# A change to a kernel

A Trainium2 kernel in Tile. Each change is traced through the code before it is run; then its result is given, and at the end why.

## The inputs

From the reference program:

~~~python
D_MODEL = 1024
BATCH = 1
SEQ = 256
DEPTH = 2
D_MIX = D_MODEL
HEAD_DIM = 64
N_Q_HEADS = 8
N_KV_HEADS = 2
GQA_GROUP = N_Q_HEADS // N_KV_HEADS
D_ATTN = N_Q_HEADS * HEAD_DIM
D_KV = N_KV_HEADS * HEAD_DIM
WINDOW = 128
ATT_BLOCK = 128
N_BUCKETS = 32
MAX_DISTANCE = 128
D_CONV = D_MIX // 4
CONV_WIDTH = 3
D_SGU = D_MIX // 4
SGU_GROUPS = 4
SGU_GROUP_DIM = D_SGU // SGU_GROUPS
SGU_CHUNK = 128
IN_SPLITS = (D_ATTN, D_KV, D_KV, D_CONV, D_CONV, D_CONV, D_SGU, D_SGU)
D_IN = D_ATTN + 2 * D_KV + 3 * D_CONV + 2 * D_SGU
PEER_HEADS = 8
PEER_TOPK = 16
N_KEYS = 128
N_EXPERTS = N_KEYS * N_KEYS
PEER_QDIM = 256
PEER_HALF = PEER_QDIM // 2
PEER_TOKEN_BLOCK = 128
EPS = 1e-6
NEG_INF = -1e30
kernel_name = "hybrid_conv_swa_sgu_peer_adaln"
_drawn_inputs = setup_inputs
def setup_inputs(seed: int = 0) -> dict:
    key = jax.random.key(seed)
    ks = jax.random.split(key, 20)
    f32 = jnp.float32
    nrm = lambda k, shape, s: jax.random.normal(k, shape, f32) * s
    return {
        "x": nrm(ks[0], (BATCH, SEQ, D_MODEL), 1.0),
        "c": nrm(ks[1], (BATCH, D_MODEL), 1.0),
        "rel_bias": nrm(ks[2], (N_BUCKETS, N_Q_HEADS), 0.5),
        "w_ada": nrm(ks[3], (DEPTH, D_MODEL, 6 * D_MODEL), 0.5 * D_MODEL ** -0.5),
        "b_ada": nrm(ks[4], (DEPTH, 6 * D_MODEL), 0.02),
        "norm1_g": 1.0 + nrm(ks[5], (DEPTH, D_MODEL), 0.02),
        "norm2_g": 1.0 + nrm(ks[6], (DEPTH, D_MODEL), 0.02),
        "w_in": nrm(ks[7], (DEPTH, D_MODEL, D_IN), D_MODEL ** -0.5),
        "q_norm_g": 1.0 + nrm(ks[8], (DEPTH, HEAD_DIM), 0.02),
        "k_norm_g": 1.0 + nrm(ks[9], (DEPTH, HEAD_DIM), 0.02),
        "attn_sink": nrm(ks[10], (DEPTH, N_Q_HEADS), 0.5),
        "conv_w": nrm(ks[11], (DEPTH, CONV_WIDTH, D_CONV), CONV_WIDTH ** -0.5),
        "sgu_w": nrm(ks[12], (DEPTH, SGU_GROUPS, SGU_CHUNK, SGU_CHUNK), SGU_CHUNK ** -0.5),
        "sgu_b": 1.0 + nrm(ks[13], (DEPTH, SGU_GROUPS, SGU_CHUNK), 0.02),
        "out_norm_g": 1.0 + nrm(ks[14], (DEPTH, D_MIX), 0.02),
        "w_out": nrm(ks[15], (DEPTH, D_MIX, D_MODEL), D_MIX ** -0.5),
        "peer_wq": nrm(ks[16], (DEPTH, D_MODEL, PEER_HEADS * PEER_QDIM), D_MODEL ** -0.5),
        "peer_sub_keys": nrm(ks[17], (DEPTH, PEER_HEADS, 2, N_KEYS, PEER_HALF), PEER_HALF ** -0.5),
        "peer_down": nrm(ks[18], (DEPTH, N_EXPERTS, D_MODEL), D_MODEL ** -0.5),
        "peer_up": nrm(ks[19], (DEPTH, N_EXPERTS, D_MODEL), 0.5 * PEER_HEADS ** -0.5),
    }
def setup_inputs(seed=0):
    import zlib
    import numpy as np
    out = dict(_drawn_inputs(seed))
    spreads = {}
    factors = {'norm1_g': 5.384,
     'norm2_g': 8.0,
     'q_norm_g': 8.0,
     'k_norm_g': 8.0,
     'attn_sink': 8.0,
     'sgu_b': 8.0,
     'out_norm_g': 6.218}
    for name, (base, spread) in spreads.items():
        noise = np.random.default_rng([zlib.crc32(name.encode()), seed]).standard_normal(out[name].shape)
        drawn = base * np.exp(spread * noise) if base else spread * noise
        out[name] = __import__('jax').numpy.asarray(drawn.astype(out[name].dtype))
    for name, factor in factors.items():
        out[name] = (out[name] * factor).astype(out[name].dtype)
    return out
~~~

## The kernel

This version passes the check below. Parts that the changes do not touch are left out, as marked.

~~~python
from collections import deque
from contextlib import ExitStack
import concourse.bass as bass
import concourse.tile as tile
from concourse import mybir
from concourse._compat import with_exitstack
from concourse.masks import make_identity
F32 = mybir.dt.float32
F32R = mybir.dt.float32r
F16 = mybir.dt.float16
U32 = mybir.dt.uint32
AF = mybir.ActivationFunctionType
OP = mybir.AluOpType
AX = mybir.AxisListType
P = 128
DEPTH = 2
S = 256
DC = 8
D = 1024
# ... lines 20 to 29 left out
IN_ORDER = ('q0', 'q1', 'kv', 'sv', 'cc', 'ch', 'cb', 'su')
WHOLE_IN = ((0, 1, 2, 3, 4, 5, 6, 7, 8, 9, 10, 11, 12, 13, 14, 15), (0, 1))
WHOLE_PQ = (0, 1)
WHOLE_OUT = ((4, 5), ())
OUT_ORDER = ((4, 5, 1, 0, 2, 6, 7, 3), (4, 5, 0, 3, 2, 1, 6, 7))
PLAN0 = ((5, 'qk_sums'), (7, 'k_norm lg01'), (8, 'exp sm01'), (9, 'v_tok lg00 sm00'), (10, 'lg10 lg11'), (11, 'pt01 pt00 cz'), (12, 'sm11 inv0 sm10 sg'), (13, 'pt10 pt11 pv0 inv1 ao0'), (14, 'cy as0 gs4 pv1 an0'), (15, 'gn4 mix'), (16, 'ao1 as1 sqrt'), (18, 'an1'), (19, 'gs6'), (20, 'gn6'))
# ... lines 36 to 42 stand in the diff
WHERE_LAG = 3
SETS_LAG = 6
SETS_KNOWN = 22
D_FIRST = 8
DOT_SLOW = 0.3
DOT_RATE = (0.85, 0.92)
# ... lines 49 to 55 stand in the diff
ASIDES_AT = ((20,) * 6 + tuple(range(46, 125, 5)), (20,) * 6 + (60, 72))
ASIDES_UP = (4, 100)
F_FIRST = 4
F_LAST = 124
FOLD_LAG = 4
FILL = 1.5
FILL_DOWN = (2.2, 2.1)
FIRST = 6
# ... lines 64 to 70 stand in the diff
    assert off == n and len(out) <= 3
# ... lines 72 to 78 stand in the diff
    work = ctx.enter_context(tc.tile_pool(name="work", bufs=1))
    rest_of = ctx.enter_context(tc.tile_pool(name="rest", bufs=1))
    psum = ctx.enter_context(tc.tile_pool(name="psum", bufs=1, space=bass.MemoryType.PSUM))
    dram = ctx.enter_context(tc.tile_pool(name="dram", bufs=1, space=bass.MemoryType.DRAM))
    ident = consts.tile([P, P], F32, name="ident")
# ... lines 84 to 91 left out
    nc.vector.scalar_tensor_tensor(centre, bdiag, -1.0 / 64, ident, op0=OP.mult, op1=OP.add)
# ... lines 93 to 110 left out
    pairs = rest_of.tile([P, 2, S - min(DENSE)], F32, name="pairs")
    fold = [rest_of.tile([P, S - t], F32, name=f"fold{n}") for n, t in enumerate(DENSE)]
    for n, t in enumerate(DENSE):
        for off, m in token_sets(S - t):
            nc.vector.tensor_reduce(fold[n][:, off:off + m], ident.rearrange("p (g n) -> p n g", n=m), op=OP.add,
                                    axis=AX.X)
    pair_in = [dram.tile([S - t, 2, P], F32, name=f"pair_in{n}") for n, t in enumerate(DENSE)]
    dot_in = [dram.tile([S - t, D], F32, name=f"dot_in{n}") for n, t in enumerate(DENSE)]
    x_dram = dram.tile([P, DC * S], F32, name="x_dram")
    def region(at, *shape):
        n = 1
        for s in shape:
            n *= s
        v = flat[:, at:at + n]
        if len(shape) == 2:
            v = v.rearrange("p (a b) -> p a b", b=shape[1])
        elif len(shape) == 3:
            v = v.rearrange("p (a b c) -> p a b c", b=shape[1], c=shape[2])
        return v
    X = region(56 * S, DC, S)
# ... lines 131 to 133 left out
    R_HF = region(104 * S, DC, S)
# ... lines 135 to 148 left out
    R_PT = region(76 * S, 6, 4 * P)
    R_VN = region(88 * S, 2, 256)
    R_MX = region(92 * S, 2, S)
    R_H = region(37 * S, DC, S)
    R_QT = region(64 * S, 16, S)
# ... lines 154 to 161 stand in the diff
    R_OH = region(104 * S, 4, S).rearrange("p a b -> p (a b)").bitcast(F16).rearrange(
        "p (h i k) -> p h i k", h=8, i=16)
    R_TE = region(64 * S, 16, S).rearrange("p a b -> p (a b)").bitcast(F16).rearrange(
        "p (b h j i k) -> p b h j i k", b=2, h=8, j=2, i=16)
    R_TS = region(112 * S, 2, 8 * 32)
# ... lines 167 to 169 left out
    jobs = deque()
    ready = deque()
# ... lines 172 to 178 left out
    scale_at = rest_of.tile([P, DC], F32, name="scale_at")
    nc.vector.tensor_scalar(scale_at, vec[:, 0, V_ADA + SC1:V_ADA + SC1 + DC], 1.0, None, op0=OP.add)
    for half in range(2):
        ps = psum.tile([P, 512], F32, name="g", tag="g", bufs=2)
        nc.tensor.matmul(ps, ones[0:1, 0:1].to_broadcast([1, P]), R_C[:, half * 512:(half + 1) * 512],
# ... lines 184 to 189 stand in the diff
        unit = []
        last = []
        open = {}
        seq = []
        later = []
        aside = 0
        asides = deque()
        limits = []
        starts = []
        ring = []
    def dma_ahead(upto):
# ... lines 201 to 207 stand in the diff
                if half == 0:
                    Src.open[unit] = stream.tile([P, 2, D], F32, name="raw", tag="raw", bufs=UNITS)
                raw = Src.open[unit][:, half, :]
            if kind == "pair":
                pass
            elif len(src.shape) == 3 and kind in ("whole", "second"):
                raw_to = Src.open[unit]
                if kind == "second":
# ... lines 216 to 218 left out
            else:
                nc.sync.dma_start(raw, src)
            raws[Src.loaded] = raw
            Src.loaded += 1
    fills = deque(), deque()
    def run_fill(budget):
        Src.credit = min(budget, Src.credit + budget)
        while (fills[0] or fills[1]) and Src.credit > 0:
            cost, fn = (fills[1] or fills[0]).popleft()
            fn()
            Src.credit -= cost
    def ada_chunk(layer, col, raw):
        nc.vector.scalar_tensor_tensor(raw, raw, 1.0, cact, op0=OP.mult, op1=OP.mult,
                                            accum_out=mods[layer][:, col:col + 1])
# ... lines 233 to 236 left out
    def ada_end(layer, col, n):
        if (col + 1) % n == 0:
            lo = col + 1 - n
            m = mods[layer][:, lo:lo + n]
            if n == 1 and SC1 <= lo < SC1 + 8:
                nc.vector.tensor_scalar(m, m, scale_at[:, lo - SC1:lo - SC1 + 1],
                                        vec[:, layer, V_N1 + lo - SC1:V_N1 + lo - SC1 + 1], op0=OP.add, op1=OP.mult)
                return
            nc.vector.tensor_add(m, m, vec[:, layer, V_ADA + lo:V_ADA + lo + n])
            if lo // 8 in (SC1 // 8, SC2 // 8):
                at = lo % 8 + (V_N1 if lo // 8 == SC1 // 8 else V_N2)
                nc.vector.scalar_tensor_tensor(m, m, 1.0, vec[:, layer, at:at + n], op0=OP.add, op1=OP.mult)
# ... lines 249 to 251 left out
    def load_more(k):
        while Src.loaded < min([len(Src.seq)] + Src.limits) and (
                Src.unit[Src.loaded] is None or before(Src.loaded) <= Src.ring[k + 1] - 2):
            dma_ahead(Src.loaded + 1)
    def cast_step(late=None):
# ... lines 257 to 260 left out
        while Src.later and before(Src.later[0][0]) <= Src.ring[k + 1] - 1 - QUEUE_LAG:
            nc.scalar.dma_start(*Src.later.pop(0)[1:])
        kind, _, arg = Src.seq[k]
        raw = raws.pop(k)
        Src.cast += 1
        if kind == "aside":
            Src.asides.append((k, lambda: ada_chunk(arg[0], arg[1], raw)))
        elif kind == "ada":
            ada_chunk(arg[0], arg[1], raw)
        elif kind == "first":
            pass
# ... lines 272 to 279 stand in the diff
                else:
                    nc.vector.scalar_tensor_tensor(lo, raw, arg, hi.bitcast(F32), op0=OP.mult,
                                                   op1=OP.subtract)
            with tc.high_priority(offset=AHEAD):
                if arg is None:
                    nc.scalar.copy(hi, raw)
                else:
                    nc.scalar.activation(hi, raw, AF.Copy, scale=arg)
                if late is None:
                    low()
                else:
                    late.append(low)
            ready.append((hi, lo))
        load_more(k)
        return True
    def run_aside(least=4):
        if Src.asides and Src.asides[0][0] <= Src.cast - least:
            Src.asides.popleft()[1]()
    def run_late(late):
        while late:
            late.pop(0)()
    def next_chunk(ahead=2, late=None):
        while len(ready) < 1 + ahead and cast_step(late):
            pass
        return ready.popleft()
    def ada(layer, groups, kind="ada"):
        return [(kind, w_ada[layer, p], (layer, p)) for g in groups for p in range(8 * g, 8 * g + 8)]
    def mix(a, b, first=0, last=None):
        last = len(a) if last is None else last
# ... lines 309 to 315 left out
    def mats(src, layer, n, kind="mat"):
        return [(kind, src[layer, p], None) for p in range(n)]
    seq = []
    for layer in range(DEPTH):
# ... lines 320 to 330 left out
        dn, un = ([("pair", None, None) if n % 2 else ("second" if n % 4 == 0 else "whole", w[layer, n // 2], None)
                   for n in range(128)] for w in (down, up))
        for n, at in enumerate(AHEAD_AT):
            c = AHEAD_FIRST + n
            dn[c] = ("early", down[layer, c // 2, :, c % 2, :], region(at * S, D))
        aside = ada(1, [0, 1, 2, 3, 4] if layer + 1 < DEPTH else [5], "aside")
        for n, at in reversed(tuple(enumerate(ASIDES_AT[layer]))):
            dn.insert(at, aside[n])
        if layer + 1 < DEPTH:
            un = mix(un, aside[len(ASIDES_AT[layer]):], *ASIDES_UP)
        Src.starts.append(len(seq))
        seq += dn + un
    Src.seq = seq
    for t in seq:
        Src.ring.append(Src.ring[-1] + was if Src.ring else 0)
        was = t[0] not in ("early", "aside", "first")
    Src.ring.append(Src.ring[-1] + was)
    for n, t in enumerate(seq):
        if t[0] in ("early", "aside", "first"):
# ... lines 350 to 359 left out
    def products(dst, w, cols, k, start, stop, **kw):
        hi, lo = w
        if lo is None:
            nc.tensor.matmul(dst, hi[:, cols], k[0], start=start, stop=stop, **kw)
            return
        nc.tensor.matmul(dst, hi[:, cols], k[0], start=start, stop=False, **kw)
        nc.tensor.matmul(dst, lo[:, cols], k[0], start=False, stop=False, **kw)
        nc.tensor.matmul(dst, hi[:, cols], k[1], start=False, stop=stop, **kw)
    def part(w, whole, d):
        return (whole[:, d, :],) if w[1] is None else (hh[:, 0, d, :S], hh[:, 1, d, :S])
# ... lines 370 to 373 left out
    def bank(tag, bufs):
        return psum.tile([P, 512], F32, name=tag, tag=tag, bufs=bufs)
    def rstd(dst, ss, n):
        nc.scalar.activation(dst, ss, AF.Sqrt, scale=1.0 / n, bias=eps)
# ... lines 378 to 384 left out
    def preload(func, after):
        nc.scalar.activation(spare, after, func, scale=0.0, bias=eps)
    def updates(acc, mod, g):
        return [lambda d=d: nc.vector.scalar_tensor_tensor(
            X[:, d, :], acc[d // 2][:, (d % 2) * S:(d % 2 + 1) * S], mod[:, g + d:g + d + 1], X[:, d, :],
            op0=OP.mult, op1=OP.add) for d in range(DC)]
# ... lines 391 to 394 left out
    def inv_rms(ss):
        r = work.tile([P, 2], F32, name="rn", tag="rn", bufs=2)
        rstd(r, ss[:, :2], D)
        return spread(r)[:, :S]
    def scaled(dst, mod, sc, sh, rs, d):
        nc.vector.scalar_tensor_tensor(R_H[:, d, :], X[:, d, :], mod[:, sc + d:sc + d + 1], rs,
                                       op0=OP.mult, op1=OP.mult)
        nc.scalar.activation(dst, R_H[:, d, :], AF.Identity, bias=mod[:, sh + d:sh + d + 1])
    def first_norm():
# ... lines 404 to 408 left out
        def step(d):
            for _ in range(3):
                cast_step()
            scaled(R_HF[:, d, :], mods[0], SC1, SH1, rs, d)
        return step
    def bridge(layer, sc, sh, update, late):
        mod = mods[layer]
        w = [next_chunk(ahead=0)[0] for _ in range(2)]
        ps = [bank("ch", 2) for _ in range(2)]
# ... lines 418 to 430 left out
        for d in range(DC):
            update[d]()
        for d in range(DC):
            nc.scalar.activation(R_U[:, d, :S], X[:, d, :], AF.Copy, scale=mod[:, sc + d:sc + d + 1])
# ... lines 435 to 440 left out
        run_late(late)
# ... lines 442 to 445 left out
        r = work.tile([P, 2], F32, name="rn", tag="rn", bufs=2)
        rstd(r, ss[:, :2], D)
# ... lines 448 to 451 left out
        shift = work.tile([P, 2], F32, name="shift", tag="shift", bufs=2)
# ... lines 453 to 459 left out
        def scale(d):
# ... lines 461 to 466 left out
        def second_pair(dst):
            w = [next_chunk(ahead=0), next_chunk(ahead=0)]
            scale(0)
            make(0)
            make(1)
            for d in range(DC):
                if d % 2 == 0 and d + 2 < DC:
                    scale(d + 2)
                    make(d + 2)
                    make(d + 3)
                if d == 4:
                    cast_step(late)
# ... lines 479 to 482 left out
            run_late(late)
# ... lines 484 to 491 left out
    def tables(layer, after=None):
        if after is not None:
# ... lines 494 to 496 left out
        q.dma_start(R_BIAS, rel_bias)
        q.dma_start(R_SW, sgu_w[layer])
        q.dma_start(R_SB, sgu_b[layer])
        return lambda: tables_rest(layer)
    def tables_rest(layer):
# ... lines 502 to 504 left out
        qg = work.tile([P, 1], F32, name="qg", tag="qg", bufs=1)
        nc.vector.tensor_scalar(qg, vec[:, layer, V_QG:V_QG + 1], 0.125, None, op0=OP.mult)
        return qg
# ... lines 508 to 512 left out
    def mixing(layer, qg, update=None, late=None):
        mod = mods[layer]
        def first_q(y, shift):
            b = work.tile([P, 2], F32, name="sq", tag="sq", bufs=1)
            nc.vector.tensor_scalar(b, shift, qg, None, op0=OP.mult)
            for j in range(2):
                nc.scalar.activation(R_P[:, j, :], y[:, j, :], AF.Identity, scale=qg, bias=b[:, j:j + 1])
                nc.scalar.activation(R_SQ[:, j, :], y[:, j, :], AF.Square, bias=shift[:, j:j + 1])
        def evac(n, ps):
            pair = GROUPS.index(IN_ORDER[n])
            if pair < 2:
                nc.scalar.activation(R_P[:, 2 * pair:2 * pair + 2, :].rearrange("p a b -> p (a b)"), ps,
                                     AF.Copy, scale=qg)
                nc.scalar.activation(R_SQ[:, 2 * pair:2 * pair + 2, :].rearrange("p a b -> p (a b)"), ps,
                                     AF.Square)
            else:
                nc.scalar.activation(R_P[:, 2 * pair:2 * pair + 2, :].rearrange("p a b -> p (a b)"), ps,
                                     AF.Copy)
                if pair == 2:
                    nc.scalar.activation(R_SQ[:, 4, :], ps[:, :S], AF.Square)
        rq = work.tile([P, 20], F32, name="rq", tag="rq", bufs=1)
        def qk_sums():
            ss = bank("g", 2)
            for b in range(2):
                for c in range(5):
                    at = (b * 4 + c) * 2 if c < 4 else 16 + 2 * b
                    nc.tensor.matmul(ss[:, at:at + 2], R_SQ[:, c, b * P:(b + 1) * P], bdiag[:, 0:128:64],
                                     start=True, stop=True)
            rstd(rq, ss[:, :20], 64)
        def k_norm():
# ... lines 543 to 548 left out
            nc.vector.scalar_tensor_tensor(R_KN[:, 0, :], R_P[:, 4, :], vec[:, layer, V_KG:V_KG + 1],
                                           ps[:, :S], op0=OP.mult, op1=OP.mult)
# ... lines 551 to 556 left out
        ms = [work.tile([P, 4, 8], F32, name=f"m{b}", tag=f"m{b}", bufs=1) for b in range(2)]
        sink = vec[:, layer, V_SINK:V_SINK + 8]
        def logits(b, kv):
            w = P if b == 0 else S
            per = 512 // w
            rows = slice(64 * kv, 64 * kv + 64)
            for c0 in range(0, 4, per):
                ps = bank("acc", 4)
                for c in range(c0, c0 + per):
                    nc.tensor.matmul(ps[:, (c - c0) * w:(c - c0 + 1) * w],
                                     R_P[rows, c, b * P:(b + 1) * P], R_KN[rows, 0, :w],
                                     start=True, stop=True)
                for c in range(c0, c0 + per):
                    h, at = 4 * kv + c, (b * 4 + c) * 2 + kv
                    nc.vector.scalar_tensor_tensor(ls[b][:, h, :], ps[:, (c - c0) * w:(c - c0 + 1) * w],
                                                   rq[:, at:at + 1], R_BIAS[:, h, S - w:],
                                                   op0=OP.mult, op1=OP.add)
        def softmax(b, kv):
            m, hs = ms[b], slice(4 * kv, 4 * kv + 4)
            nc.vector.tensor_reduce(m[:, 0, hs], ls[b][:, hs, :], op=OP.max, axis=AX.X)
            nc.vector.tensor_tensor(m[:, 0, hs], m[:, 0, hs], sink[:, hs], op=OP.max)
            nc.vector.tensor_scalar(m[:, 1, hs], m[:, 0, hs], -1.0, None, op0=OP.mult)
            nc.vector.tensor_sub(m[:, 2, hs], sink[:, hs], m[:, 0, hs])
            for h in range(4 * kv, 4 * kv + 4):
                nc.scalar.activation(ls[b][:, h, :], ls[b][:, h, :], AF.Exp, bias=m[:, 1, h:h + 1],
                                     accum_out=m[:, 3, h:h + 1])
# ... lines 583 to 585 left out
        def p_trans(b, kv):
            for sb in range(b + 1):
# ... lines 588 to 591 left out
                at = kv if b == 0 else 2 + 2 * sb + kv
                nc.scalar.copy(R_PT[:, at, :], ps)
        pvs = {}
        def pv(b, kv):
            if kv == 0:
                pvs[b] = bank("acc", 4)
            rows = slice(64 * kv, 64 * kv + 64)
            for sb in range(b + 1):
                at = kv if b == 0 else 2 + 2 * sb + kv
# ... lines 601 to 624 left out
        def whole_norm(chunks, t, r):
            for c in chunks:
                nc.vector.scalar_tensor_tensor(R_M[:, c, t], R_Y[:, c, t], vec[:, layer, V_OG + c:V_OG + c + 1],
                                               r, op0=OP.mult, op1=OP.mult)
# ... lines 629 to 642 left out
        def sgu_norm():
            ps = bank("g", 2)
            for b in range(2):
                for c in range(2):
                    at = (2 * b + c) * P
                    nc.tensor.matmul(ps[:, at:at + P], R_P[:, 6 + c, b * P:(b + 1) * P], centre,
                                     start=True, stop=True)
            st = work.tile([P, 8], F32, name="st", tag="st", bufs=1)
            vn = R_VN.rearrange("p b (g c) -> p (b g) c", g=4)
            nc.scalar.activation(vn, ps.rearrange("p (g c) -> p g c", g=8), AF.Square)
            nc.vector.tensor_reduce(st, vn, op=OP.add, axis=AX.X)
# ... lines 654 to 656 left out
        def sgu_mix():
            ps = bank("g", 2)
            for c in range(2):
                for b in range(2):
                    at = (2 * c + b) * P
                    for g in range(2):
                        rows = slice(64 * g, 64 * g + 64)
                        nc.tensor.matmul(ps[rows, at:at + P],
# ... lines 665 to 670 left out
        def conv_z():
            nc.vector.tensor_mul(R_Z[:, :, 2:], R_P[:, 8:10, :], R_P[:, 10:12, :])
            for c in range(2):
                wv = lambda j: vec[:, layer, V_CONV + 3 * c + j:V_CONV + 3 * c + j + 1]
                nc.vector.tensor_scalar(R_CV[:, c, :], R_Z[:, c, 0:S], wv(0), None, op0=OP.mult)
                for j in (1, 2):
                    nc.vector.scalar_tensor_tensor(R_CV[:, c, :], R_Z[:, c, j:j + S], wv(j), R_CV[:, c, :],
                                                   op0=OP.mult, op1=OP.add)
        def conv_y():
            nc.vector.tensor_mul(R_Y[:, 4:6, :], R_CV, R_P[:, 12:14, :])
        def group_sums(a):
# ... lines 682 to 687 left out
            r = work.tile([P, 2], F32, name="rg", tag="rg", bufs=2)
# ... lines 689 to 699 left out
        bufs = {}
        def chunk(n):
            if n % 2 == 0:
                bufs[n // 2] = bank("ch", 2)
            chunk_mm(bufs[n // 2][:, (n % 2) * S:(n % 2 + 1) * S], next_chunk())
# ... lines 705 to 724 left out
        plan = {at: names.split() for at, names in (PLAN0, PLAN1)[layer]}
        def run_tasks(at):
            for name in plan.get(at, ()):
                tasks[name]()
        if layer == 0:
# ... lines 730 to 732 left out
            qg = tables(0, R_HF[:, 4, 0:1])()
            for n, ps in enumerate(pss):
                evac(n, ps)
        else:
            first = 4
            outputs, second_pair = bridge(layer, SC1, SH1, update, late)
# ... lines 739 to 744 left out
        for n in range(2, 16):
            if n >= first:
                chunk(n)
                if n % 2 == 1:
                    evac(n // 2, bufs[n // 2])
            run_tasks(n)
        run_tasks(16)
        acc = [bank("acc", 4) for _ in range(4)]
        late = []
        for n, k in enumerate(OUT_ORDER[layer]):
            if n == 4:
                nc.gpsimd.dma_start(R_KEYS, keys[layer])
            if n < 7:
                w = next_chunk()
            else:
# ... lines 760 to 762 left out
                cast_step(late)
# ... lines 764 to 768 left out
        return updates(acc, mod, G1), late
    known = []
    def retrieval(layer, update, late):
        known.clear()
        T = DENSE[layer]
# ... lines 774 to 812 left out
        def ranks():
# ... lines 814 to 822 left out
            nc.vector.tensor_scalar(g, p, 15.5, -8.0, op0=OP.is_gt, op1=OP.mult)
            nc.vector.scalar_tensor_tensor(u, u, 1.0, g, op0=OP.add, op1=OP.mult)
# ... lines 825 to 830 left out
        def times(b, j):
            index = R_TE[:, 1, :, j] if b else narrowed[:, :, j, :, None].to_broadcast([P, 8, 16, 16])
            nc.vector.tensor_tensor(R_OH, R_OH, index, op=OP.mult)
# ... lines 834 to 842 left out
        def gate():
            g = sel[:, 2, :].rearrange("p (h k) -> p h k", h=8)
            nc.vector.tensor_reduce(red[:, :8], g, op=OP.add, axis=AX.X)
            nc.vector.reciprocal(red[:, :8], red[:, :8])
            nc.vector.tensor_mul(g, g, red[:, :8][:, :, None].to_broadcast([P, 8, 16]))
        def choose():
            nc.vector.scalar_tensor_tensor(chosen[:, 0, :], sel[:, 1, :], float(P), sel[:, 0, :], op0=OP.mult,
                                           op1=OP.add)
            nc.vector.tensor_copy(chosen[:, 1, :], sel[:, 2, :])
        def to_picks(b):
# ... lines 853 to 856 left out
            at = picks[:, b * P // 4:(b + 1) * P // 4]
            g = ps[:, 2 * P:3 * P]
            high = R_HIGH[:, b, :]
            nc.scalar.activation(high, g, AF.Copy, scale=GATE_SCALE)
            nc.scalar.copy(parts[:, 0, t], high)
            nc.scalar.copy(at[:, :, 1, :], ps[:, P:2 * P].rearrange("p (g t) -> p g t", t=4))
            nc.scalar.copy(at[:, :, 0, :], ps[:, 0:P].rearrange("p (g t) -> p g t", t=4))
            return lambda: nc.vector.scalar_tensor_tensor(parts[:, 1, t], g, GATE_SCALE, high, op0=OP.mult,
                                                          op1=OP.subtract)
        def scores(pair):
            ps = bank("g", 2)
            for b in range(2):
                for j in range(2):
                    hp = 2 * pair + j
                    at = (2 * b + j) * P
                    nc.tensor.matmul(ps[:, at:at + P], R_QT[:, hp, b * P:(b + 1) * P],
# ... lines 873 to 877 left out
        outputs, second_pair = bridge(layer, SC2, SH2, update, late)
# ... lines 879 to 885 left out
        preload(AF.Gelu, R_H[:, DC - 1, 0:1])
# ... lines 887 to 889 left out
        Src.limits = [Src.starts[layer] + AHEAD_FIRST + n for n in (9, 12)]
# ... lines 891 to 898 left out
        def rest():
            scores(7)
            Src.limits.pop(0)
# ... lines 902 to 924 left out
    def experts(layer, rest):
        T = DENSE[layer]
        TS = S - T
        SETS = token_sets(TS)
        NG = T // 4
        acts = flat[:, :P * T].rearrange("p (i t) -> p i t", t=T)
# ... lines 931 to 941 stand in the diff
        def release(row):
            if not any(row is r for r in retired):
                free.append(row)
        def dot_rows():
            for half in range(2):
                ps = bank("g", 2)
                for d in range(4):
                    nc.tensor.transpose(ps[:TS, d * P:(d + 1) * P], R_HX[:, 4 * half + d, T:], ident)
                nc.scalar.copy(R_DROW[:TS, half * 512:(half + 1) * 512], ps[:TS, :])
        def dot_spread(s):
            off, n = SETS[s]
            for h in range(P // n):
                nc.gpsimd.dma_start(R_DX[s][h * n:(h + 1) * n, :], R_DROW[off:off + n, :])
        def spread_picks(s):
            off, n = SETS[s]
            for h in range(P // n):
                nc.gpsimd.dma_start(pairs[h * n:(h + 1) * n, :, off:off + n],
                                    chosen[T - P + off:T - P + off + n, :, h * n:(h + 1) * n])
        def spread_rest():
            nc.gpsimd.dma_start(pair_in[layer], chosen[T - P:, :, :])
            nc.gpsimd.dma_start(dot_in[layer], R_DROW[:TS, :])
            for s in range(1, len(SETS)):
                off, n = SETS[s]
                for c in range(2):
                    src = pair_in[layer][off:off + n, c, :].rearrange("t (h k) -> h t k", k=n)
                    nc.gpsimd.dma_start(pairs[:, c, off:off + n], src)
                src = dot_in[layer][off:off + n, :]
                src = bass.AP(tensor=src.tensor, offset=src.offset, ap=[[0, P // n]] + list(src.ap))
                nc.gpsimd.dma_start(R_DX[s], src)
        def where(s):
# ... lines 972 to 1008 stand in the diff
            vals = picks[:, g].rearrange("p k (a b) -> p (k a) b", b=2)
            nc.vector.tensor_tensor(both, iota2[:, None, :, :].to_broadcast([P, 4, P, 2]),
                                    vals[:, :, None, :].to_broadcast([P, 4, P, 2]), op=OP.is_equal)
        def factors(g):
            tile4 = R_ON[g % 2]
# ... lines 1014 to 1017 left out
            for i in range(2):
                nc.scalar.activation(og[0][:, 0, i, :], oh[:, 0, i, :], AF.Copy,
                                     scale=parts[:, 0, t + i:t + i + 1])
                nc.scalar.activation(og[1][:, 0, i, :], oh[:, 0, i, :], AF.Copy,
                                     scale=parts[:, 1, t + i:t + i + 1])
                nc.scalar.activation(og[0][:, 1, i, :], oh[:, 1, i, :], AF.Copy,
                                     scale=parts[:, 0, t + 2 + i:t + 3 + i])
                nc.scalar.activation(og[1][:, 1, i, :], oh[:, 1, i, :], AF.Copy,
                                     scale=parts[:, 1, t + 2 + i:t + 3 + i])
            onehots[g] = on, og
        def gate_mm(g):
            on, og = onehots.pop(g)
# ... lines 1030 to 1036 left out
        def gate_use(g, ps, done):
            v = ps.rearrange("p (t i) -> p i t", t=4)
            a = acts[:, :, 4 * g:4 * g + 4]
            if done < 128:
                nc.scalar.activation(a[:, done:], v[:, done:], AF.Copy, scale=1.0 / GATE_SCALE)
            if done:
                nc.vector.scalar_tensor_tensor(a[:, :done], a[:, :done], 1.0 / GATE_SCALE, v[:, :done],
                                               op0=OP.mult, op1=OP.mult)
        def gelu(pair, ps, tdone):
            i = 2 * pair
            v = ps.rearrange("p (i t) -> p i t", i=2)
            if tdone < T:
                nc.scalar.activation(acts[:, i:i + 2, tdone:], v[:, :, tdone:T], AF.Gelu)
            if tdone:
                tmp = region(120 * S + pair % 2 * 2 * T, 2, T)
                nc.scalar.activation(tmp[:, :, :tdone], v[:, :, :tdone], AF.Gelu)
                return tmp
            return None
        def act_use(pair, tmp, tdone):
            if tmp is not None:
# ... lines 1057 to 1068 stand in the diff
            def folds(d):
                for s, (off, n) in enumerate(SETS):
                    at = (d % 2) * S + T + off
                    nc.tensor.matmul(acc[d // 2][:, at:at + n], R_SUM[s][:, d * P:(d + 1) * P], fold[layer][:, off:off + n],
                                     start=False, stop=True, skip_group_check=True)
            free.extend(SLOTS_UP)
# ... lines 1075 to 1086 stand in the diff
                        run_aside(1)
                if i == 127 and layer + 1 < DEPTH:
                    cast_step()
                    cast_step(late)
                for d in range(DC):
                    add(i, d, u)
                    if i == 127 and d >= FOLD_LAG:
                        folds(d - FOLD_LAG)
                if i == 120 and layer + 1 < DEPTH:
                    preload(AF.Sqrt, acts[:, i, 0:1])
                if i == 64 * S // T + 5:
                    nc.sync.dma_start(X.rearrange("p a b -> p (a b)"), x_dram)
                if i == 56 * S // T + 4 and layer + 1 < DEPTH:
                    others = tables(layer + 1)
                if i == 124 and layer + 1 < DEPTH:
                    qg = others()
            for d in range(DC - FOLD_LAG, DC):
                folds(d)
# ... lines 1105 to 1111 stand in the diff
        shown = 0
        gdone = 0
        made = 0
        make = False
        compared = []
        waiting = []
        pend = deque()
        start = None
        for i in range(128):
# ... lines 1121 to 1123 left out
            chunk_mm(ps[:, j * S:(j + 1) * S], next_chunk(), T, R_HX)
            while waiting:
                g, gp = waiting.pop(0)
                gate_use(g, gp, 2 * pair)
                gdone = g + 1
            if j == 1:
                tdone = 4 * gdone
                pend.append((pair, gelu(pair, ps, tdone), tdone))
                if len(pend) > 1:
                    act_use(*pend.popleft())
            while compared:
                factors(compared.pop(0))
# ... lines 1136 to 1140 left out
            if i == 0:
                for n in range(min(FIRST_LOWER, len(fills[0]))):
                    fills[0].popleft()[1]()
                rest()
            if i == 2:
# ... lines 1146 to 1152 stand in the diff
                known_to[0] = SETS[0][1]
                fetch()
            if start is None:
                run_fill(FILL_DOWN[layer] if begin is None else FILL_DOWN[layer] - 1.2 * DOT_SLOW)
            if known:
                known_at.append((i + PICKS_LAG, known.pop()))
                if begin is None:
                    begin = i
                    spread_picks(0)
            while lower and lower[0][0] <= i:
                lower.pop(0)[1]()
            while known_at and known_at[0][0] <= i:
                lower.append((i + LOWER_LAG, known_at.pop(0)[1]()))
                shown += 1
            if start is None and shown == 2 and not lower:
# ... lines 1168 to 1173 left out
                free.extend(SLOTS_OPEN)
            elif start is not None and i >= start + FLUSH:
                want = min(NG, -(-NG * (i - FLUSH + 1 - start) // (G_LAST - FLUSH - start)))
                if want < NG and i % 2:
                    want = sent
                while sent < want and not waiting:
                    waiting.append((sent, gate_mm(sent)))
                    sent += 1
                    make = True
            if not retired and begin is not None and len(fills[0]) <= RETIRE:
                retired.extend(passing)
# ... lines 1185 to 1195 stand in the diff
                    spread_rest()
# ... lines 1197 to 1216 stand in the diff
            act_use(*pend.popleft())
        while waiting:
# ... lines 1219 to 1228 stand in the diff
    manual = ExitStack()
    update, late, qg = None, None, None
    for layer in range(DEPTH):
        hh = split_halves()
        update, late = mixing(layer, qg, update, late)
        rest = retrieval(layer, update, late)
        update, late, qg = experts(layer, rest)
    for d in range(DC):
        update[d]()
        if d in OUT_AT:
            at = max([0] + [n + 1 for n in OUT_AT if n < d])
            nc.sync.dma_start(out[:, at:d + 1, :], X[:, at:d + 1, :])
    manual.close()
def _t5_buckets():
    import numpy as np
    n = np.arange(256)
    large = np.floor(np.log(np.maximum(n, 1) / 16.0) / np.log(128 / 16.0) * 16 + 1e-9).astype(np.int64) + 16
    return np.where(n < 16, n, np.minimum(large, 31))
def kernel(**inputs):
    import numpy as np
# ... lines 1249 to 1251 left out
    a = {k: np.asarray(v) for k, v in inputs.items()}
    L = DEPTH
    def cols(v):
        return v.reshape(v.shape[0], -1, P).transpose(0, 2, 1)
    q_perm = np.concatenate([np.arange(64) + 64 * h for c in range(4) for h in (c, c + 4)])
    out_perm = np.concatenate([q_perm, np.arange(512, 1024)])
    sv = np.arange(1792, 2048)
    su = np.arange(1536, 1792)
    cb, cc, ch = (np.arange(768 + 256 * i, 1024 + 256 * i) for i in range(3))
    groups = dict(zip(GROUPS, (q_perm[:256], q_perm[256:], np.arange(512, 768), sv, cc, ch, cb, su)))
    in_perm = np.concatenate([groups[g] for g in IN_ORDER])
    def tiles(w):
        k, n = w.shape[1:]
        return np.ascontiguousarray(
            w.reshape(L, DC, P, n // P, P).transpose(0, 3, 2, 1, 4)).reshape(L, n // P, P, D)
    og = a["out_norm_g"][:, out_perm]
    conv = a["conv_w"].reshape(L, 3, 2, P).transpose(0, 3, 2, 1).reshape(L, P, 6)
    qg = np.concatenate([a["q_norm_g"]] * 2, axis=1)[:, :, None]
    kg = np.concatenate([a["k_norm_g"]] * 2, axis=1)[:, :, None]
    sink = np.broadcast_to(a["attn_sink"][:, None, :], (L, P, 8))
    vec = np.concatenate([cols(a["b_ada"]), cols(a["norm1_g"]), cols(a["norm2_g"]), cols(og), sink, conv,
                          qg, kg], axis=2).transpose(1, 0, 2)
    dist = np.arange(P)[:, None] + P - np.arange(256)[None, :]
    inside = (dist >= 0) & (dist < P)
    bias = a["rel_bias"][_t5_buckets()[np.clip(dist, 0, 255)]].transpose(0, 2, 1)
    bias = np.where(inside[:, None, :], bias, np.float32(-1e30))
    sb = a["sgu_b"].reshape(L, 2, 2, 1, P)
    sb = np.broadcast_to(sb, (L, 2, 2, 64, P)).transpose(0, 2, 3, 1, 4).reshape(L, P, 2, P)
    def pairs(w):
        return w.reshape(L, P // 2, 2, P, D).transpose(0, 1, 3, 2, 4)
    w_in = tiles(a["w_in"][:, :, in_perm])
    up_rows = a["peer_up"].reshape(L, P, P, D).transpose(0, 2, 1, 3)
    arrays = {
        "x_t": a["x"][0].T.reshape(DC, P, S).transpose(1, 0, 2),
        "c": a["c"],
        "vec": vec,
        "w_ada": a["w_ada"].transpose(0, 2, 1).reshape(L, 48, P, D),
        "w_first": w_in[0, :FIRST].reshape(FIRST, P, DC, P).transpose(2, 1, 0, 3).reshape(DC, P, FIRST * P),
        "w_in": w_in,
        "w_out": a["w_out"][:, out_perm, :].reshape(L, DC, P, D),
# ... lines 1292 to 1300 stand in the diff
    }
    arrays = {"in_" + k: np.ascontiguousarray(v) for k, v in arrays.items()}
    nc = _bacc.Bacc("TRN2", target_bir_lowering=False, num_devices=1,
                     dynamic_dma_scratch_size=4096)
    args = [nc.dram_tensor(k, v.shape, mybir.dt.from_np(v.dtype), kind="ExternalInput").ap()
            for k, v in arrays.items()]
    args.append(nc.dram_tensor("out_t", (P, DC, S), F32, kind="ExternalOutput").ap())
# ... lines 1308 to 1311 left out
    return np.ascontiguousarray(y.transpose(1, 0, 2).reshape(D, S).T)[None]
~~~

## The check

Each version is built for the chip and then run in the instruction-level simulator with its race detector on. The run must end, and the outputs must be finite and agree with the reference within bounds. A version can fail by a data race, a semaphore race, a deadlock, NaN or inf, wrong values, a read of memory that it has not written, or a refusal by the build. The simulator fills memory that was never written with NaN and refuses most reads of bytes that still belong to an earlier tile. Tile gives a tile its slot at its first write; tiles of one tag take their slots in the order in which the code first writes them, while other ready work may be reordered; a deadlock over slots is found when the kernel is built. The race detector takes semaphore waits and drains, with what follows from them, as order. Queue order serves between TensorE's matmuls and transposes, except in the row-tile case below; on another engine it does not order a compute instruction's write after an earlier compute instruction's read, whatever the distance. It also counts as data races, when nothing orders them, two engines on one PSUM bank and 32-partition quadrant, reads included; two matmuls from different row tiles of one tiling mode into one bank and quadrant; and two Pool instructions in which different Q7 cores both read or both write the same 16 partitions, the cores being counted from each operand's start partition. A wait on an engine's compute instruction covers its earlier compute instructions. Most reads of SBUF or PSUM bytes last written under another tensor's name are refused, padding included.

## Change 1, to the kernel above

~~~diff
--- before.py
+++ after.py
@@ -36,7 +36,7 @@
 PLAN1 = ((5, 'qk_sums k_norm'), (6, 'v_tok'), (7, 'lg10 exp'), (8, 'lg01 lg00 sm00'), (10, 'lg11'), (11, 'sm01 cz'), (12, 'sg'), (13, 'pt00 pt01 sm10 pv0'), (14, 'inv0 ao0 cy pt10'), (15, 'sm11 pt11 inv1 gs4 pv1 as0 ao1 gn4 mix'), (16, 'as1 an0'), (17, 'an1 sqrt'), (20, 'gs6 gn6'))
 G_LAST = 124
 OUT_AT = (3, 5, 6, 7)
-DENSE = (168, 160)
+DENSE = (160, 156)
 QUEUE_LAG = 4
 PICKS_LAG = 2
 LOWER_LAG = 1
@@ -49,7 +49,8 @@
 DOT_FAST = 1.6
 RETIRE = 9
 AHEAD_AT = (12, 16, 36, 40, 44, 48, 52, 56, 60, 64, 68, 100, 28, 32)
-KEPT = 100
+PASSING = ((36, 40), (44, 48), (52, 56), (60, 64), (28, 32))
+SPARE = (1, 2)
 FLUSH = 6
 FIRST_LOWER = 1
 AHEAD_FIRST = 4
@@ -64,7 +65,7 @@
 SUMS_AT = 5
 def token_sets(n):
     out, off = [], 0
-    for m in (64, 32, 16, 8):
+    for m in (64, 32, 16, 8, 4):
         if n & m:
             out.append((off, m))
             off += m
@@ -72,7 +73,7 @@
     return out
 @with_exitstack
 def hybrid_trunk(ctx: ExitStack, tc: tile.TileContext, x_in, c_in, vec_in, w_ada, w_first, w_in, w_out, w_pq,
-                 keys, down, down_rows, up, up_rows, rel_bias, sgu_w, sgu_b, out):
+                 keys, down, up, expert_rows, rel_bias, sgu_w, sgu_b, out):
     nc = tc.nc
     consts = ctx.enter_context(tc.tile_pool(name="consts", bufs=1))
     stream = ctx.enter_context(tc.tile_pool(name="stream", bufs=1))
@@ -154,8 +155,8 @@
     R_ON = [region(at * S, D).bitcast(F16).rearrange("p (k c) -> p k c", k=4) for at in (112, 116)]
     assert max(DENSE) * P <= 88 * S
     R_HX = region(88 * S, DC, S)
-    SLOTS_OPEN = [region(at * S, D) for at in (96, 104)]
-    SLOTS_UP = [region(at * S, D) for at in (88, 92, 112, 116)]
+    SLOTS_OPEN = [region(at * S, 2, D) for at in (96, 104)]
+    SLOTS_UP = [region(at * S, 2, D) for at in (88, 112)]
     R_S = region(20 * S, 2, 16, P)
     R_KEYS = region(96 * S, 16, P)
     R_CAND = region(96 * S, 8, 80)
@@ -184,6 +185,7 @@
                          start=True, stop=True)
         nc.scalar.activation(cact[:, half * 512:(half + 1) * 512], ps, AF.Silu)
     class Src:
+        side = None
         credit = 0.0
         loaded = 0
         cast = 0
@@ -201,7 +203,9 @@
         while Src.loaded < min(upto, len(Src.seq)):
             kind, src, raw = Src.seq[Src.loaded]
             if kind == "aside":
-                raw = stream.tile([P, D], F32, name="aside", tag=("hi", "lo")[Src.aside % 2], bufs=3)
+                if Src.aside % 2 == 0:
+                    Src.side = stream.tile([P, 2, D], F32, name="aside", tag="split", bufs=3)
+                raw = Src.side[:, Src.aside % 2, :]
                 Src.aside += 1
             elif kind not in ("early", "first"):
                 unit, half = Src.unit[Src.loaded]
@@ -272,8 +276,8 @@
         elif kind in ("whole", "early", "second", "pair"):
             ready.append((raw, None))
         else:
-            hi = stream.tile([P, D], F32R, name="hi", tag="hi", bufs=3)
-            lo = stream.tile([P, D], F32R, name="lo", tag="lo", bufs=3)
+            split = stream.tile([P, 2, D], F32R, name="split", tag="split", bufs=3)
+            hi, lo = split[:, 0, :], split[:, 1, :]
             def low():
                 if arg is None:
                     nc.vector.tensor_sub(lo, raw, hi.bitcast(F32))
@@ -931,11 +935,16 @@
         R_WHERE, R_DOTS = (region(127 * S, 2, TS)[:, n, :] for n in range(2))
         onehots = {}
         spots = work.tile([P, 4, D], F32, name="spots", tag="hh", bufs=1)
-        R_DX = R_SUM = [spots[:, n, :] for n in range(len(SETS))]
+        R_DX = [spots[:, n, :] for n in range(len(SETS))]
+        R_SUM = [spots[:, n, :] for n in range(len(SETS), 4)]
         R_DROW = spots[:, 3, :]
-        beyond = [region(at * S, D) for at in (80, 84) if at * S >= P * T]
+        spare_rows = [stream.tile([P, 2, D], F32, name="row", tag="split", bufs=3) for _ in range(SPARE[layer])]
+        if len(R_SUM) < len(SETS):
+            sums_at = spare_rows.pop()
+            R_SUM = [sums_at[:, 0, :], R_SUM[-1], sums_at[:, 1, :]]
+        assert P * T <= 80 * S
         passing = []
-        free = deque([spots[:, n, :] for n in range(len(SETS), 3)] + [region(108 * S, D)] + beyond)
+        free = deque([region(80 * S, 2, D)] + spare_rows)
         held = {}
         known_to = [0]
         retired = []
@@ -972,37 +981,34 @@
             off, n = SETS[s]
             nc.vector.tensor_scalar(R_WHERE[:, off:off + n].bitcast(U32), pairs[:, 0, off:off + n],
                                     float(layer * P * P), None, op0=OP.add)
-        quota = [2]
+        quota = [1]
         def fetch():
-            while free and len(held) < min(2 * TS, known_to[0]) and quota[0] > 0:
+            while free and len(held) < min(TS, known_to[0]) and quota[0] > 0:
                 quota[0] -= 1
-                n = len(held)
-                k = n % TS
-                held[n] = free.popleft()
+                k = len(held)
+                held[k] = free.popleft()
                 nc.gpsimd.indirect_dma_start(
-                    out=held[n], out_offset=None, in_=rows if n >= TS else down_rows[:, :],
+                    out=held[k].rearrange("p a b -> p (a b)"), out_offset=None, in_=expert_rows[:, :],
                     in_offset=bass.IndirectOffsetOnAxis(ap=R_WHERE[:, k:k + 1].bitcast(U32), axis=0))
         def which(k):
             s = [off <= k < off + n for off, n in SETS].index(True)
             return s, k == SETS[s][0]
         def dot(k):
-            row = held[k]
-            nc.vector.scalar_tensor_tensor(row, row, 1.0, R_DX[which(k)[0]], op0=OP.mult, op1=OP.mult,
-                                           accum_out=R_DOTS[:, k:k + 1])
-            release(row)
-            fetch()
-        def dot_acts(lo, hi):
-            nc.scalar.activation(R_DOTS[:, lo:hi], R_DOTS[:, lo:hi], AF.Gelu)
-            nc.vector.tensor_mul(R_DOTS[:, lo:hi], R_DOTS[:, lo:hi], pairs[:, 1, lo:hi])
+            row, w = held[k][:, 0, :], R_DOTS[:, k:k + 1]
+            nc.vector.scalar_tensor_tensor(row, row, 1.0, R_DX[which(k)[0]], op0=OP.mult, op1=OP.mult, accum_out=w)
+            nc.scalar.activation(w, w, AF.Gelu)
+            nc.scalar.activation(w, w, AF.Copy, scale=pairs[:, 1, k:k + 1])
         def add_row(k):
-            row, w = held[TS + k], R_DOTS[:, k:k + 1]
+            row, w = held[k][:, 1, :], R_DOTS[:, k:k + 1]
             s, first = which(k)
             if first:
                 nc.vector.tensor_scalar(R_SUM[s], row, w, None, op0=OP.mult)
             else:
                 nc.vector.scalar_tensor_tensor(R_SUM[s], row, w, R_SUM[s], op0=OP.mult, op1=OP.add)
-            free.append(row)
+            release(held[k])
             fetch()
+        def step(n):
+            (add_row if n % 2 else dot)(n // 2)
         def compare(g):
             tile4 = R_ON[g % 2]
             both = tile4[:, 0:2].rearrange("p k (a n b) -> p (k a) n b", a=2, b=2)
@@ -1057,12 +1063,10 @@
                 i = 2 * pair
                 a = acts[:, i:i + 2, :tdone]
                 nc.vector.tensor_mul(a, a, tmp[:, :, :tdone])
-        rows = up_rows[:, :]
-        def combine(layer, late, dotted):
+        def combine(layer, late, done):
             qg = None
-            jobs = [(0, k) for k in range(dotted, TS)] + [(1, k) for k in range(TS)]
+            begun = done
             acc = [bank("acc", 4) for _ in range(DC // 2)]
-            added = 0
             def add(i, d, u):
                 nc.tensor.matmul(acc[d // 2][:, (d % 2) * S:(d % 2) * S + T], u[:, d * P:(d + 1) * P], acts[:, i, :],
                                  start=i == 0 and d % 2 == 0, stop=False, skip_group_check=True)
@@ -1075,12 +1079,9 @@
             fetch()
             for i in range(128):
                 u = next_chunk()[0]
-                while added < min(len(jobs), -(-len(jobs) * (i - F_FIRST + 1) // (F_LAST - F_FIRST))):
-                    kind, k = jobs[added]
-                    (add_row if kind else dot)(k)
-                    added += 1
-                    if not kind and k == TS - 1:
-                        dot_acts(dotted, TS)
+                while done < min(2 * TS, begun - (begun - 2 * TS) * (i - F_FIRST + 1) // (F_LAST - F_FIRST)):
+                    step(done)
+                    done += 1
                 run_aside()
                 if i == 126:
                     while Src.asides:
@@ -1105,7 +1106,7 @@
             return updates(acc, mods[layer], G2), qg
         manual.enter_context(tc.manual_schedule())
         begin = None
-        dotted = 0
+        done = 0
         due = 0.0
         known_at = []
         lower = []
@@ -1146,7 +1147,7 @@
                 dot_rows()
             if i == 4:
                 dot_spread(0)
-            quota[0] = 2 if start is None else 2 * TS
+            quota[0] = 1 if start is None else TS
             fetch()
             if begin is not None and i == begin + WHERE_LAG:
                 where(0)
@@ -1185,11 +1186,10 @@
                 for row in [row for row in free if any(row is r for r in passing)]:
                     free.remove(row)
             n = i - AHEAD_FIRST
-            if 0 <= n < len(AHEAD_AT) and AHEAD_AT[n] >= 28:
+            if 1 <= n < len(AHEAD_AT) and AHEAD_AT[n - 1:n + 1] in PASSING:
                 assert not retired
-                free.append(region(AHEAD_AT[n] * S, D))
-                if AHEAD_AT[n] != KEPT:
-                    passing.append(free[-1])
+                free.append(region(AHEAD_AT[n - 1] * S, 2, D))
+                passing.append(free[-1])
                 fetch()
             if begin is not None:
                 if i == begin + SETS_LAG:
@@ -1197,20 +1197,17 @@
                 if i == begin + SETS_KNOWN:
                     for s in range(1, len(SETS)):
                         where(s)
-                    known_to[0] = 2 * TS
-                    free.append(R_DROW)
+                    known_to[0] = TS
                     fetch()
                 if i >= begin + D_FIRST:
                     due += DOT_RATE[layer] if start is not None else DOT_SLOW if fills[0] else DOT_FAST
                 if start is not None and i < start + FLUSH:
-                    left = [k for k in held if k >= dotted and any(held[k] is r for r in passing)]
-                    due = max(due, min(max(left) + 1, dotted + 2) if left else 0)
-                    assert not left or i < start + FLUSH - 1 or max(left) < due
-                while dotted < min(TS, int(due), len(held)):
-                    dot(dotted)
-                    dotted += 1
-                    if dotted == TS:
-                        dot_acts(0, TS)
+                    left = [k for k in held if 2 * k + 1 >= done and any(held[k] is r for r in passing)]
+                    due = max(due, min(2 * max(left) + 2, done + 2) if left else 0)
+                    assert not left or i < start + FLUSH - 1 or 2 * max(left) + 1 < due
+                while done < min(2 * TS, int(due), 2 * len(held)):
+                    step(done)
+                    done += 1
             if start is not None and i % 4 == 3:
                 run_aside()
         while pend:
@@ -1219,10 +1216,8 @@
             g, gp = waiting.pop(0)
             gate_use(g, gp, 128)
         assert made == sent == NG
-        if dotted < TS:
-            dot_acts(0, dotted)
         late = []
-        update, qg = combine(layer, late, dotted)
+        update, qg = combine(layer, late, done)
         return update, late, qg
     def split_halves():
         return work.tile([P, 2, DC, S], F32R, name="hh", tag="hh", bufs=1)
@@ -1292,9 +1287,9 @@
         "w_pq": tiles(a["peer_wq"]),
         "keys": a["peer_sub_keys"].transpose(0, 4, 1, 2, 3).reshape(L, P, 16, P),
         "down": pairs(a["peer_down"].reshape(L, P, P, DC, P).transpose(0, 2, 4, 3, 1).reshape(L, P, P, D)),
-        "down_rows": a["peer_down"].reshape(L, P, P, D).transpose(0, 2, 1, 3).reshape(L * P * P, D),
         "up": pairs(up_rows),
-        "up_rows": up_rows.reshape(L * P * P, D),
+        "expert_rows": np.stack([a["peer_down"].reshape(L, P, P, D).transpose(0, 2, 1, 3), up_rows],
+                                axis=3).reshape(L * P * P, 2 * D),
         "rel_bias": bias,
         "sgu_w": a["sgu_w"].transpose(0, 3, 1, 2),
         "sgu_b": sb,
~~~

### Trace

1. The diff in order.
- `DENSE` becomes (160, 156), so TS becomes 96 and 100.
- `PASSING` and `SPARE` replace `KEPT`.
- `token_sets` gains 4.
- Arguments `down_rows` and `up_rows` merge into `expert_rows`.
- `SLOTS_OPEN` and `SLOTS_UP` become 2-row regions.
- Asides, two at a time, and hi/lo pairs share the stream tag "split", bufs=3.
- `R_SUM` leaves `R_DX`; spare rows also come from tag "split".
- `fetch` reads one 2*D row per partition for each token. `dot` applies Gelu and the gate per column. `add_row` releases the row, and `step` alternates the two.
- `combine` runs the remaining steps.
- `where` for later sets sets `known_to` to TS, and `R_DROW` is no longer freed.
- The host stacks down and up rows.

2. Sets. 96 = 64+32 gives two sets. 100 = 64+32+4 gives three, so `assert off == n and len(out) <= 3` holds. For the last set `fold` uses `m=4`, and 128/4 = 32 groups. In `spread_rest` the source is 32 x 4 x 4 elements for the destination `pairs[:, c, off:off+4]`, 128 x 4, with partition 4h+t. This is the order of `R_DX[2]`, a 4-row block repeated 32 times. It closes.

3. Regions. D = 4*S. `acts` ends at 160*128 = 20480 = 80*S in layer 0 and at 78*S in layer 1, so `region(80*S, 2, D)` at 80..88 starts above it and ends where `R_HX` starts. `SLOTS_OPEN` covers 96..112, `SLOTS_UP` 88..96 and 112..120. `R_WHERE` and `R_DOTS` start at 127*S and take 200 of 256 columns. Gelu's `tmp` starts at 120*S and takes at most 4*160 = 640 columns, ending below 123*S. Nothing overlaps.

4. Passing rows. At i=7, n=3: `AHEAD_AT[2:4]` = (36, 40), listed. n=5, 7 and 9 give (44,48), (52,56) and (60,64); n=13 gives (28,32). Each pair is adjacent, so the 2-row region covers the two early chunks already multiplied. The object appended to `passing` is the object in `free`, so the `is` tests still match. Closed.

5. Values. `expert_rows` stacks on axis 3 and reshapes to [L*P*P, 2*D], with down first and up second. `held[k][:, 0, :]` feeds the dot and `[:, 1, :]` the sum. The index has one offset per 2*D row, and `where` adds layer*P*P. `step(2k)` is dot(k), `step(2k+1)` is add_row(k). The weight column is written by VectorE, passed through two ScalarE activations and read by VectorE; Tile places these waits on tracked tile accesses. `scale=pairs[:, 1, k:k+1]` is a [P, 1] fp32 pointer, which the Trainium skill's ScalarE page allows. Correct.

6. Sums. In layer 0, `R_SUM` is spots 2 and 3, and spot 3 is also `R_DROW`. The first add into spot 3 is at k=64, step 129. `spread_rest` reads `R_DROW` at begin+6, and k=64 is fetched only after `known_to` reaches TS at begin+22. In layer 1, `R_SUM` is [sums_at 0, spots 3, sums_at 1]. Each set's first add uses `tensor_scalar`, which writes without reading. No unwritten read arises.

7. Tag "split": space. Before, 3 hi + 3 lo of 4 KiB made 24 KiB; now 3 slots of 8 KiB also make 24 KiB. Space is unchanged, but holders are added: `spare_rows` takes one tile in layer 0 and two in layer 1. Question: do asides, which need the same slots, still fit?

8. Demand. `ASIDES_AT` is unchanged: six asides sit at position 20 of `dn` in both layers. Earlier these six took hi, lo, hi, lo, hi, lo, exactly all six 4 KiB slots. Now they take three `Src.side` tiles, exactly all three slots. One spare row makes four tiles in layer 0; in layer 1 the row tile and the sums tile make five.

9. When an aside leaves. `cast_step` only appends it to `Src.asides`; the read is `ada_chunk`, called by `run_aside`. In the printed down loop the sole call is `if start is not None and i % 4 == 3: run_aside()`. `start` is None until `shown == 2 and not lower`. With one aside per four trips, the first pair tile is released only after two such calls.

10. When a spare row is first written. `free` starts as [region 80, spare...]. After i = begin+3, `known_to` is 64 and `quota` 1 allows one fetch per trip. held[0] is region 80 and held[1] is the spare tile, on the next trip. `release` returns the tile to `free`, since spares are never in `passing`, so later rows reuse it and it lives on into `combine`. In layer 1 the sums tile is first written at step 1 and read by `folds` at i=127.

11. Case a: asides loaded first. All three slots hold asides when the Pool queue reaches held[1]. That gather waits for a slot. `dot(1)` on VectorE comes from `due`, which grows from begin+8 and, through `DOT_FAST` or `DOT_SLOW`, before `start` exists. `tc.manual_schedule()`, entered before the down loop, keeps VectorE's instructions in the order written, so with `dot(1)` ahead of the first `ada_chunk` the asides that must free the slot stand behind the instruction needing it. This is a cycle, provided at least two dots are due before `start`. `DOT_FAST` 1.6 reaches dot(1), step 2, within two trips; begin+8 falling before `start` is expected because two blocks of picks must both be shown and lowered.

12. Case b: the spare is first. Two slots remain in layer 0, so the third aside tile waits for the first pair to be read. The printed default load is `nc.sync.dma_start(raw, src)`, and the chunks behind it on that queue feed the trips before `start`. VectorE work on those trips, `act_use` for one, needs their matmuls and precedes `ada_chunk`. A cycle again. In layer 1 the second aside tile already waits if both spares are live.

13. Test for an escape. A `run_aside` in the fills or in an unseen part of the down loop would release pairs sooner. Lines 902 to 924, 1136 to 1140 and 1168 to 1173 are left out and cannot be judged. Six asides matched to six slots, and the next ones only at 46 and 60, fit the reading that the first ones stay until `start`.

14. Remaining places. At i=4, `combine` begins from `begun` and reaches 2*TS at i=123, as -(begun-2*TS)*120//120 gives the full rest. The assertion on `left` depends on the unseen value of `start` and stays open. Odd pairing does not occur, as 40 and 8 asides are even.

15. Weighing. Arithmetic, regions and row layout hold. The heavy point is the shared "split" tag: four or five long-lived tiles over three slots, with releases behind their own waiters in either order. A slot deadlock found at build is the forecast, tempered by the omitted fill lines.

Verdict before the run: it deadlocks (chance of passing: 42 in 100).

### Result

The version deadlocked.

~~~text
DeadlockException: Deadlock detected!
Tile row_1601 (needed by I-1946, InstDMACopy from kernel.py::990) is waiting for a slot of tag 'split' of pool 'stream' (bufs=3); all of that tag's slots are held by aside_1697, aside_1700, aside_1703.
If the tiles on a line above must be live at the same time, raise bufs= for their tag or give some of them another tag.
  line 1303, in kernel: with _tile.TileContext(nc, schedule_with_timeline_sim=True) as tc:
~~~

## Trying a fix

Step 11 found it: `row_1601` waits for tag 'split' while `aside_1697`, `aside_1700` and `aside_1703` hold its three slots. `(20,) * 6` in `ASIDES_AT` must leave `SPARE` its slots, one in layer 0 and two in layer 1, so both entries need fewer early asides.

~~~diff
--- before.py
+++ after.py
@@ -55,5 +55,5 @@
 FIRST_LOWER = 1
 AHEAD_FIRST = 4
-ASIDES_AT = ((20,) * 6 + tuple(range(46, 125, 5)), (20,) * 6 + (60, 72))
+ASIDES_AT = ((20,) * 4 + tuple(range(56, 125, 5)), (20,) * 2 + (72, 72, 90, 90, 108, 108))
 ASIDES_UP = (4, 100)
 F_FIRST = 4
~~~

Before `start` two aside tiles plus one row fill the three slots in layer 0; one aside tile, the row and the sums do so in layer 1. Later pairs come after the `run_aside` calls that free their slots. Layer 0 keeps 18 asides in `dn` and moves 22 to `un`; layer 1 keeps its eight. The remaining risks are a late `start`, which rests on omitted lines, and a second fault such as the assertion on `left`. Chance of passing: 64 in 100.

The patched version passed the check.

The run confirms that one row and two aside tiles fit layer 0's three slots, and two and one layer 1's; it was not run on a chip. The patch cures the fault, giving up earlier prefetch. Of the 22 asides in "moves 22 to `un`", only four move: 18 were in `un` before. That later slots free in time was a guess, since left-out lines set `start`; the pass bears it out. Moving 46 and 51 and layer 1's spacing were not tested alone.

## Why change 1 failed

Tile's rule decides it: a slot is taken at first write, and tiles of one tag are first written in code order. A row behind waiting asides gets its slot only by their reads, and those `run_aside` withholds until `start`. The reads are then written behind work that needs the row, and `tc.manual_schedule()` keeps each engine's written order in the down loop, which closes the cycle. In the kernel before, the early asides could fill every `hi` and `lo` slot, since gathered rows came only from regions and `spots`.

On a chip. The build stops while the instructions are being ordered, so no program exists and nothing reaches a chip.

The trace in hindsight. The forecast was right, and steps 8 to 11 decided it; the message shows case a of step 11. One sentence of step 12 is false: before `start`, `act_use` puts no work on VectorE. `gdone` stays 0 until `gate_mm` results are used, which needs `i >= start + FLUSH`, so `tdone` is 0, `gelu` returns None and `act_use` skips its multiply. The forecast did not need that sentence. In step 3 "Nothing overlaps" is too broad: by address `SLOTS_UP` lies on `R_HX` (88..96) and on `R_ON` (112..120). The rows get these bytes only in `combine`, after the down loop that uses both.

Case b in step 12, the spare written first, was not run: the asides held all slots. Its "A cycle again" is unproven, since its one named example fails and what else waits behind the load is a guess. Step 11 also leans on `start` coming late, which left-out lines set, and it states that as a condition; step 13 names an unseen `run_aside` as the escape. The result rules that escape out: no unseen `run_aside` frees the slots in time. The message does not name the instruction behind which the asides' reads wait, so `dot(1)` in that place remains step 11's inference. The assertion on `left` that step 14 left open holds in the patched version, which leaves it alone.

To carry over. When a change makes new long-lived tiles share a tag with other tiles, count the tiles held together at each first write against `bufs`, and, where `tc.manual_schedule()` keeps each engine's written order, find whether the read that releases them is written behind the instruction that needs the slot, or behind one that waits for it.
